# A change to a kernel

A Trainium2 kernel in raw Bass. Each change is traced through the code before it is run; then its result is given, and at the end why.

## The inputs

From the reference program:

~~~python
D_MODEL = 1024
BATCH = 1
SEQ = 1024
DEPTH = 2
CHUNK = 64
D_MIX = D_MODEL
M_HEADS = 4
M_HEAD_DIM = 128
M_WIDTH = M_HEADS * M_HEAD_DIM
CONV_K = 4
A_HEADS = 8
A_KV_HEADS = 2
A_HEAD_DIM = 64
A_WIDTH = A_HEADS * A_HEAD_DIM
A_KV_WIDTH = A_KV_HEADS * A_HEAD_DIM
WINDOW = 128
WIN_CHUNKS = WINDOW // CHUNK
ROPE_THETA = 10000.0
D_FF = 4 * D_MODEL
EPS = 1e-6
SPLIT_SIZES = (M_WIDTH, M_WIDTH, M_WIDTH, M_HEADS, M_HEADS, M_WIDTH, A_WIDTH, A_KV_WIDTH, A_KV_WIDTH)
P_IN = sum(SPLIT_SIZES)
kernel_name = 'hymba_mlstm_swa_block'
_drawn_inputs = setup_inputs
def setup_inputs(seed: int = 0) -> dict:
    key = jax.random.key(seed)
    ks = jax.random.split(key, 16)
    f32 = jnp.float32
    x = jax.random.normal(ks[0], (BATCH, SEQ, D_MODEL), f32)
    norm1_g = 1.0 + 0.02 * jax.random.normal(ks[1], (DEPTH, D_MODEL), f32)
    w_in = jax.random.normal(ks[2], (DEPTH, D_MODEL, P_IN), f32) * D_MODEL ** -0.5
    conv_w = jax.random.normal(ks[3], (DEPTH, CONV_K, 2 * M_WIDTH), f32) * CONV_K ** -0.5
    conv_b = 0.02 * jax.random.normal(ks[4], (DEPTH, 2 * M_WIDTH), f32)
    i_bias = 0.1 * jax.random.normal(ks[5], (DEPTH, M_HEADS), f32)
    f_bias = jnp.broadcast_to(jnp.linspace(3.0, 6.0, M_HEADS, dtype=f32), (DEPTH, M_HEADS)) + 0.1 * jax.random.normal(ks[6], (DEPTH, M_HEADS), f32)
    gate_b = jnp.concatenate([i_bias, f_bias], axis=-1)
    mlstm_norm_g = 1.0 + 0.02 * jax.random.normal(ks[7], (DEPTH, M_WIDTH), f32)
    q_norm_g = 1.0 + 0.02 * jax.random.normal(ks[8], (DEPTH, A_HEAD_DIM), f32)
    k_norm_g = 1.0 + 0.02 * jax.random.normal(ks[9], (DEPTH, A_HEAD_DIM), f32)
    sinks = 0.5 * jax.random.normal(ks[10], (DEPTH, A_HEADS), f32)
    w_out = jax.random.normal(ks[11], (DEPTH, D_MIX, D_MODEL), f32) * D_MIX ** -0.5
    norm2_g = 1.0 + 0.02 * jax.random.normal(ks[12], (DEPTH, D_MODEL), f32)
    w_ff1 = jax.random.normal(ks[13], (DEPTH, D_MODEL, D_FF), f32) * D_MODEL ** -0.5
    w_ff2 = jax.random.normal(ks[14], (DEPTH, D_FF, D_MODEL), f32) * D_FF ** -0.5
    return {'x': x, 'norm1_g': norm1_g, 'w_in': w_in, 'conv_w': conv_w, 'conv_b': conv_b,
            'gate_b': gate_b, 'mlstm_norm_g': mlstm_norm_g, 'q_norm_g': q_norm_g, 'k_norm_g': k_norm_g,
            'sinks': sinks, 'w_out': w_out, 'norm2_g': norm2_g, 'w_ff1': w_ff1, 'w_ff2': w_ff2}
def setup_inputs(seed=0):
    import zlib
    import numpy as np
    out = dict(_drawn_inputs(seed))
    spreads = {}
    factors = {'norm1_g': 3.334,
     'conv_b': 6.906,
     'mlstm_norm_g': 5.852,
     'q_norm_g': 8.0,
     'k_norm_g': 8.0,
     'sinks': 8.0}
    for name, (base, spread) in spreads.items():
        noise = np.random.default_rng([zlib.crc32(name.encode()), seed]).standard_normal(out[name].shape)
        drawn = base * np.exp(spread * noise) if base else spread * noise
        out[name] = __import__('jax').numpy.asarray(drawn.astype(out[name].dtype))
    for name, factor in factors.items():
        out[name] = (out[name] * factor).astype(out[name].dtype)
    return out
~~~

## The kernel

This version passes the check below. Parts that the changes do not touch are left out, as marked.

~~~python
import math
from contextlib import ExitStack
import concourse.bass as bass
from concourse import mybir
F32 = mybir.dt.float32
F32R = mybir.dt.float32r
BF16 = mybir.dt.bfloat16
ALU = mybir.AluOpType
ACT = mybir.ActivationFunctionType
AX = mybir.AxisListType
P = 128
D = 1024
S = 1024
DEPTH = 2
NT = S // P
KT = D // P
MH = 4
AH, KVH, DH = 8, 2, 64
TAPS = 4
FF = 4 * D
CH = FF // 256
EPS = 1e-6
UA, UB, UC, UF = 10, 12, 8, 4 * CH
U = UA + UB + UC + UF
GW = 258
# ... lines 26 to 29 left out
RING = 4
def trunk_kernel(nc, x, wtoken, wstream, rows, norm_g, cols, rope, consts, selector, out):
    LN_KAPPA = math.log(4.0 * math.sqrt(P))
    es = ExitStack()
    with es:
        def sem(name):
            return es.enter_context(nc.semaphore(name))
# ... lines 37 to 51 left out
        woh = wide_w("woh", [P, KT, D], F32R)
        wol = wide_w("wol", [P, KT, D], F32R)
        xs = Region(wide.at)("xs", [P, NT, D], F32)
        qk_r = Region(wide.at)
        qkT = qk_r("qkT", [P, NT, 2 * MH, P], F32)
        ring_r = Region(qk_r.at)
        raw = [ring_r(f"raw{s}", [P, 4 * GW], F32) for s in range(RING)]
# ... lines 59 to 65 left out
        ident = keep("ident", [P, P], F32)
# ... lines 67 to 119 left out
        gst = [tc(f"gst{b}", [P, MH, P], F32) for b in range(2)]
# ... lines 121 to 139 left out
        kTs = tr_("kTs", [P, MH, P], F32)
        kwn = tr_("kwn", [P, MH, P], F32)
        hn = tr_("hn", [P, MH, P], F32)
        mixf = tr_("mixf", [P, MH, P], F32)
# ... lines 144 to 152 left out
        ybuf = [tn(f"y{b}", [P, D], F32) for b in range(2)]
        junk = tn("junk", [P, D], F32)
        assert tn.at <= nc.sbuf_usable_end
        ps = es.enter_context(nc.psum_tensor("ps", [P, 8, 512], F32))
        G, SB, TB, OB = 0, 2, 4, 6
        zD = nc.dram_tensor("zD", [NT, P, ZW], F32, kind="Internal").ap()
        xD = nc.dram_tensor("xD", [NT, P, D], F32, kind="Internal").ap()
# ... lines 160 to 163 left out
        s_pass = sem("s_pass")
        s_x0 = [sem(f"s_x0{t}") for t in range(NT)]
        s_const = sem("s_const")
        s_par = sem("s_par")
        s_gain = sem("s_gain")
        s_raw = [sem(f"s_raw{s}") for s in range(RING)]
        w_hi, w_lo = sem("w_hi"), sem("w_lo")
        p_pe, p_act, p_dve, p_pool, p_sp = [sem(f"p_{n}") for n in ("pe", "act", "dve", "pool", "sp")]
        s_castb, s_half, s_mult = sem("s_castb"), sem("s_half"), sem("s_mult")
        n_ss, n_v, n_rs, n_y, n_tr, n_hi, n_lo = [sem(f"n_{n}") for n in ("ss", "v", "rs", "y", "tr", "hi", "lo")]
        s_spill = sem("s_spill")
        a_gN, a_abs, a_exp, a_ln, a_logf = [sem(f"a_{n}") for n in ("gN", "abs", "exp", "ln", "logf")]
        a_b, a_bN, a_aN, a_row, a_rz, a_del, a_scan = [sem(f"a_{n}") for n in ("b", "bN", "aN", "row", "rz", "del", "scan")]
        a_min, a_eM, a_eR, a_neg, a_mn, a_em, a_emN = [sem(f"a_{n}") for n in ("min", "eM", "eR", "neg", "mn", "em", "emN")]
        a_done, a_ev = sem("a_done"), sem("a_ev")
        a_out = [sem(f"a_out{b}") for b in range(4)]
        b_zq = [sem(f"b_zq{b}") for b in range(2)]
        b_gt = sem("b_gt")
        b_sq, b_ss, b_v10, b_rs, b_rc, b_rsn, b_add, b_rq = [sem(f"b_{n}") for n in ("sq", "ss", "v10", "rs", "rc", "rsn", "add", "rq")]
        b_v = [sem(f"b_v{b}") for b in range(2)]
        b_one = sem("b_one")
        b_qkt, b_qS, b_k, b_kp, b_sc, b_mx, b_nm, b_sk = [sem(f"b_{n}") for n in ("qkt", "qS", "k", "kp", "sc", "mx", "nm", "sk")]
        b_p, b_es, b_pt, b_pa, b_pd, b_pv, b_den, b_rd, b_ctx, b_ct, b_at = [
            sem(f"b_{n}") for n in ("p", "es", "pt", "pa", "pd", "pv", "den", "rd", "ctx", "ct", "at")]
        b_ao = [sem(f"b_ao{b}") for b in range(2)]
        b_go = [sem(f"b_go{b}") for b in range(2)]
# ... lines 190 to 196 stand in the diff
        c_ht, c_mix, c_mh, c_ml, c_op, c_x, c_ah, c_al = [sem(f"c_{n}") for n in ("ht", "mix", "mh", "ml", "op", "x", "ah", "al")]
        f_u, f_rel, f_uh, f_ub, f_ul, f_y, f_acc = [sem(f"f_{n}") for n in ("u", "rel", "uh", "ub", "ul", "y", "acc")]
        s_out = sem("s_out")
        PHASES = 4
        def alone(eng):
            eng.sem_inc(s_pass, 1)
# ... lines 203 to 210 left out
        def _(sp):
            def unit_a(l, n, slot):
                sp.wait_ge(w_lo, l * U + max(n + 1, RING))
                sp.dma_start(raw[slot][:], wtoken[l, n]).then_inc(s_raw[slot], 16)
            def unit(l, n, slot):
                sp.wait_ge(w_lo, l * U + (n + 1))
                sp.dma_start(raw[slot][:, 0:D], wstream[l, n - UA]).then_inc(s_raw[slot], 16)
            with sp.Fori(0, DEPTH) as l:
# ... lines 219 to 227 left out
                with sp.Fori(0, NT) as t:
                    sp.dma_start(xD[t], xs[:, t, :]).then_inc(s_spill, 16)
                for n in range(RING, UA):
# ... lines 231 to 237 left out
                for p in range(3):
                    unit(l, UA + p, (2 + p) % RING)
                sp.wait_ge(s_spill, (l + 1) * (16 * NT))
                barrier(sp, p_sp, (p_pe, p_act, p_dve, p_pool), l * PHASES + 1)
                def load_v(i, a, first):
                    sp.dma_start(v1[a][:, :, 0:DH], zD[i, :, ZA + 640:ZV].rearrange("p (g d) -> p g d", d=DH)).then_inc(b_v[a], 16)
                    sp.dma_start(v0[a][0:64, :, 0:DH], zD[i, 0:64, ZA + 640:ZV].rearrange("p (g d) -> p g d", d=DH)).then_inc(b_v[a], 16)
                    if not first:
                        sp.dma_start(v0[a][64:128, :, 0:DH], zD[i - 1, 64:128, ZA + 640:ZV].rearrange("p (g d) -> p g d", d=DH)
                                     ).then_inc(b_v[a], 16)
                def load_b(j, last):
                    if not last:
# ... lines 250 to 256 left out
                        for k in range(3):
                            s = (2 + k) % RING
                            sp.wait_ge(w_lo, l * U + (j * 3 + k) + (UA + RING + 1))
                            sp.dma_start(raw[s][:, 0:D], wstream[l, j * 3 + (k + 3)]).then_inc(s_raw[s], 16)
                        for a in range(2):
# ... lines 262 to 267 stand in the diff
                        sp.dma_start(gD[j, :, x * 512:(x + 1) * 512], acc[x][:]).then_inc(b_go[x], 16)
                load_v(0, 0, True)
                load_v(1, 1, False)
# ... lines 271 to 278 stand in the diff
                def load_c(j, first):
                    for p in range(2):
                        i = j * 2 + p
                        if not first:
                            sp.wait_ge(c_kv, l * NT + (i - 1))
                            sp.wait_ge(c_mix, l * NT + (i - 1))
# ... lines 285 to 289 left out
                                     ).then_inc(c_in[p], 16)
                        sp.dma_start(gst[p][:], gD[:, :, bass.ds(i * P, P)].rearrange("h p t -> p h t")
                                     ).then_inc(c_in[p], 16)
                        sp.dma_start(att[p][:], aD[i].rearrange("p (h d) -> p h d", h=MH)).then_inc(c_in[p], 16)
# ... lines 294 to 305 stand in the diff
                        sp.wait_ge(w_lo, l * U + (c * RING + k) + (UA + UB + UC + 1))
                        sp.dma_start(raw[(1 + k) % RING][:, 0:D], wstream[l, (c * RING + k) + (UB + UC)]
                                     ).then_inc(s_raw[(1 + k) % RING], 16)
                barrier(sp, p_sp, (p_pe, p_act, p_dve, p_pool), l * PHASES + 4)
# ... lines 310 to 314 left out
        slotC = [UC // RING] * RING
        slotF = [CH] * RING
        per_layer = [slotA[s] + slotB[s] + slotC[s] + slotF[s] for s in range(RING)]
        def landed(eng, l, slot, before, use):
            eng.wait_ge(s_raw[slot], (l * (16 * per_layer[slot]) + use * 16) + 16 * (before + 1))
        @block.scalar
        def _(act):
            def split_a(l, slot, before, use):
                landed(act, l, slot, before, use)
                nc.scalar.copy(whi[slot][:], raw[slot][:]).then_inc(w_hi, 1)
            def split_hi(l, slot, before, use, dst):
                landed(act, l, slot, before, use)
                nc.scalar.copy(dst, raw[slot][:, 0:D]).then_inc(w_hi, 1)
# ... lines 328 to 331 left out
            def norm_hi(nb, t):
                act.wait_ge(n_tr, nb * NT + (t + 1 + 2))
                bank = (TB, OB)[t % 2]
# ... lines 335 to 337 left out
            act.dma_start(ident[:], consts[0]).then_inc(s_const, 16)
# ... lines 339 to 344 left out
            nc.scalar.copy(identb[:], ident[:]).then_inc(s_castb, 1)
            nc.scalar.copy(maskb[:], zst[0][:, 0:P]).then_inc(s_castb, 1)
            with act.Fori(0, DEPTH) as l:
# ... lines 348 to 404 left out
                def step_b(j, last):
# ... lines 406 to 408 left out
                    def copy_q(a):
                        act.wait_ge(b_qkt, T[a] + 1)
                        act.wait_ge(b_sc, T[a] + 1)
                        nc.scalar.copy(qS[:], ps[:, TB, :]).then_inc(b_qS, 1)
# ... lines 413 to 434 left out
                    def copy_pT(a):
                        act.wait_ge(b_pt, T[a] + 2)
                        act.wait_ge(b_pv, T[a] + 1)
                        nc.scalar.copy(pT[:, 0:4, :].rearrange("p h k -> p (h k)"), ps[:, TB, :]).then_inc(b_pa, 1)
                    def store_ctx(a):
                        act.wait_ge(b_ct, T[a] + 1)
                        act.wait_ge(b_ao[1 - a], (l * 4 + j) * 16 + 16 * a + 1)
                        nc.scalar.copy(atb[:], ps[:, TB, :]).then_inc(b_at, 1)
                        act.wait_ge(b_at, T[a] + 2)
                        act.dma_start(aD[j * 2 + a], atb[:]).then_inc(b_ao[a], 16)
                    def split(k, jj):
                        s = (2 + k) % RING
                        act.wait_ge(b_g, l * 24 + jj * 6 + (2 * k + 2 - 6))
                        split_hi(l, s, slotA[s], jj, whi[s][:, 0:D])
# ... lines 449 to 453 left out
                    if not last:
                        split(0, j + 1)
                    copy_pT(1); ev_conv(2)
                    if not last:
# ... lines 458 to 460 left out
                    if not last:
# ... lines 462 to 466 left out
                step_b(0, False)
                with act.Fori(1, MH - 1) as j:
                    step_b(j, False)
                step_b(MH - 1, True)
# ... lines 471 to 480 stand in the diff
                    for h in range(MH):
                        e = nc.scalar.activation(pc[:, h, :], ps[:, SB, h * P:(h + 1) * P], ACT.Exp,
                                                 bias=aN[:, bass.ds(i * MH + h, 1)])
                    e.then_inc(c_p, 1)
# ... lines 485 to 500 stand in the diff
                    s = (1 + k) % RING
                    split_hi(l, s, slotA[s] + slotB[s] + slotC[s], 0, whi[s][:, 0:D])
                square(nb, 0); square(nb, 1)
                first_unit(0)
# ... lines 505 to 520 left out
                def split_f(c, k):
# ... lines 522 to 526 left out
                    split_hi(l, s, slotA[s] + slotB[s] + slotC[s], c, whi[s][:, 0:D])
                relu(0, 0); relu(0, 1)
                relu(0, 2); relu(0, 3)
                with act.Fori(1, CH) as c:
# ... lines 531 to 537 left out
        def _(pool):
            pool.sem_inc(w_lo, RING)
            nc.gpsimd.memset(half[:], -0.5).then_inc(s_half, 1)
            pool.wait_ge(s_half, 1)
            def lo(l, n, slot, hi_ap, lo_ap):
                pool.wait_ge(w_hi, l * U + n + 1)
                nc.gpsimd.tensor_tensor(lo_ap, raw[slot][:, 0:D], hi_ap.bitcast(F32), ALU.subtract).then_inc(w_lo, 1)
            def scale(nb, t):
                pool.wait_ge(n_ss, nb * NT + (t + 2))
                alone(pool)
                nc.gpsimd.tensor_scalar(ssA[:, t:t + 1], ssA[:, t:t + 1], 1.0 / D, EPS, ALU.mult, ALU.add).then_inc(n_v, 1)
# ... lines 549 to 562 left out
            with pool.Fori(0, DEPTH) as l:
                def tables(a, T, n):
                    pool.wait_ge(b_zq[a], n * 32 + 32)
                    pool.wait_ge(b_rc, T + 1)
                    for m in range(2):
                        g = rowp[:, m * DH:(m + 1) * DH].rearrange("p (a d) -> p a d", a=2)
                        cosb = ropeT[a][:, 0:32].unsqueeze(1).to_broadcast([P, 2, 32])
                        nc.gpsimd.tensor_tensor(gcs[a][:, m, 0, :].rearrange("p (a d) -> p a d", a=2), g, cosb, ALU.mult)
                        nc.gpsimd.tensor_tensor(gcs[a][:, m, 1, 0:32], rowp[:, m * DH + 32:m * DH + 64], ropeT[a][:, 64:96], ALU.mult)
                        e = nc.gpsimd.tensor_tensor(gcs[a][:, m, 1, 32:64], rowp[:, m * DH:m * DH + 32], ropeT[a][:, 32:64], ALU.mult)
                    e.then_inc(b_gt, 1)
                def swapped(a, T):
                    pool.wait_ge(b_gt, T + 1)
                    pool.wait_ge(b_add, T + 1)
                    for m, c0, nh in ((0, 0, AH), (1, 512, KVH)):
                        z3 = zq[a][:, c0:c0 + nh * DH].rearrange("p (h d) -> p h d", d=DH)
                        o3 = rsn[:, c0:c0 + nh * DH].rearrange("p (h d) -> p h d", d=DH)
                        for d0, d1 in ((0, 32), (32, 0)):
                            e = nc.gpsimd.tensor_tensor(
                                o3[:, :, d0:d0 + 32], z3[:, :, d1:d1 + 32],
                                gcs[a][:, m, 1, d0:d0 + 32].unsqueeze(1).to_broadcast([P, nh, 32]), ALU.mult)
                    e.then_inc(b_rsn, 1)
                def roots(a, T):
                    pool.wait_ge(b_ss, T + 1)
                    alone(pool)
                    nc.gpsimd.tensor_scalar(ssb[a][:], ssb[a][:], 1.0 / DH, EPS, ALU.mult, ALU.add).then_inc(b_v10, 1)
                    pool.wait_ge(b_v10, T + 1)
                    nc.gpsimd.tensor_tensor(rsb[a][:], ssb[a][:], half[:, 0:1].to_broadcast([P, 10]), ALU.pow).then_inc(b_rs, 1)
                def unit_a(n):
                    pool.wait_ge(w_hi, l * U + (n + 1))
                    nc.gpsimd.tensor_tensor(wlo[n % RING][:], raw[n % RING][:], whi[n % RING][:].bitcast(F32), ALU.subtract).then_inc(w_lo, 1)
                scales_and_units(l * 2, unit_a)
                for n in range(RING, UA):
# ... lines 596 to 600 left out
                lo(l, UA, 2, whi[2][:, 0:D], wlo[2][:, 0:D])
                lo(l, UA + 1, 3, whi[3][:, 0:D], wlo[3][:, 0:D])
                swapped(1, l * NT + 1)
                lo(l, UA + 2, 0, whi[0][:, 0:D], wlo[0][:, 0:D])
                barrier(pool, p_pool, (p_pe, p_sp, p_dve, p_act), l * PHASES + 1)
                def step_b(j, last):
                    if not (isinstance(j, int) and j == 0):
                        lo(l, j * 3 + (UA + 2), 0, whi[0][:, 0:D], wlo[0][:, 0:D])
                    if not last:
                        T, n = l * NT + (j * 2 + 2), l * 4 + j + 1
                        tables(0, T, n); tables(1, T + 1, n)
                        lo(l, j * 3 + (UA + 3), 2, whi[2][:, 0:D], wlo[2][:, 0:D])
                        swapped(0, T)
                        roots(0, T); roots(1, T + 1)
                        lo(l, j * 3 + (UA + 4), 3, whi[3][:, 0:D], wlo[3][:, 0:D])
                        swapped(1, T + 1)
                step_b(0, False)
                with pool.Fori(1, MH - 1) as j:
# ... lines 619 to 639 stand in the diff
                    for k in range(RING):
                        s = (1 + k) % RING
                        lo(l, c * 4 + (FB + k), s, whi[s][:, 0:D], wlo[s][:, 0:D])
                barrier(pool, p_pool, (p_pe, p_sp, p_dve, p_act), l * PHASES + 4)
        @block.tensor
        def _(pe):
            pe.sem_inc(n_tr, 2)
            for s_ in (b_sc, b_pt, b_pv):
                pe.sem_inc(s_, 1)
            pe.sem_inc(c_op, 2)
            def norm_t(nb, t):
                bank = (TB, OB)[t % 2]
                pe.wait_ge(n_y, nb * NT + (t + 1))
                pe.wait_ge(n_lo, nb * NT + (t + 1))
                for k in range(KT):
                    mm = pe.transpose(ps[:, bank + k // 4, (k % 4) * P:(k % 4) * P + P], ybuf[t % 2][:, k * P:(k + 1) * P], ident[:])
                mm.then_inc(n_tr, 1)
            def three(out_ap, pairs):
                n = 3 * len(pairs)
                c = 0
                for lh, ll, rh, rl in pairs:
                    for a, b in ((lh, rh), (lh, rl), (ll, rh)):
                        mm = pe.matmul(out_ap, a, b, start=(c == 0), stop=(c == n - 1))
                        c += 1
                return mm
            pe.wait_ge(s_const, 64)
            with pe.Fori(0, DEPTH) as l:
# ... lines 667 to 674 left out
                def group(g, s0):
                    pe.wait_ge(w_lo, l * U + g * 2 + (2 + RING))
# ... lines 677 to 680 left out
                pe.wait_ge(w_lo, l * U + (2 + RING))
# ... lines 682 to 689 left out
                def rows_t():
                    pe.wait_ge(a_aN, l + 1)
                    pe.wait_ge(n_lo, l * (2 * NT) + (NT + 2))
                    for t in range(NT):
                        pe.matmul(ps[0:MH, SB + t // 4, (t % 4) * P:(t % 4) * P + P], bN[:, t * MH:(t + 1) * MH], ident[:], start=True, stop=True)
                        mm = pe.matmul(ps[0:MH, TB + t // 4, (t % 4) * P:(t % 4) * P + P], aN[:, t * MH:(t + 1) * MH], ident[:], start=True, stop=True)
                    mm.then_inc(a_row, 1)
                def rows_m():
                    pe.wait_ge(a_neg, l + 1)
                    for t in range(NT):
                        mm = pe.matmul(ps[:, OB + 1, 64 + t * MH:64 + (t + 1) * MH], Mneg[:, t * P:(t + 1) * P], ident[0:MH, 0:MH], start=True, stop=True)
                    mm.then_inc(a_mn, 1)
# ... lines 702 to 709 left out
                def step_b(j):
                    T = [l * NT + j * 2, l * NT + (j * 2 + 1)]
                    H = l * 24 + j * 6
                    def big(x):
                        k3 = x // 2
                        s = (2 + k3) % RING
                        if x % 2 == 0:
                            pe.wait_ge(w_lo, l * U + j * 3 + (UA + k3 + 1 + RING))
                        pe.wait_ge(b_ev, H + (x + 1))
                        c = (x % 2) * 512
                        mm = three(ps[:, G + x % 2, :],
# ... lines 721 to 723 left out
                    def qk_t(a):
# ... lines 725 to 732 left out
                        for m in range(5):
                            mm = pe.transpose(ps[:, TB + m // 4, (m % 4) * P:(m % 4) * P + P],
                                              rq[:, m].rearrange("p a d -> p (a d)"), ident[:])
                        mm.then_inc(b_qkt, 1)
                    def scores(a):
# ... lines 738 to 741 left out
                        for h in range(AH):
# ... lines 743 to 745 left out
                            mm = pe.matmul(ps[64:128, SB + h // 4, m * P:(m + 1) * P], qS[b0:b0 + DH, m * P + 64:(m + 1) * P],
                                           kown[a][b0:b0 + DH, :], start=True, stop=True)
                        mm.then_inc(b_sc, 1)
                    def p_t(a):
# ... lines 750 to 757 left out
                        for h in range(AH):
                            mm = pe.transpose(ps[:, TB + h // 4, (h % 4) * P:(h % 4) * P + P], pr[:, h, :], ident[:])
                        mm.then_inc(b_pt, 1)
                    def pv(a):
# ... lines 762 to 768 left out
                        for h in range(AH):
                            o = (h % 4) * (DH + 2)
                            pe.matmul(ps[0:64, OB + h // 4, o:o + DH + 1], pT[:, h, 0:64], v0[a][:, h // 4, :], start=True, stop=True)
                            mm = pe.matmul(ps[64:128, OB + h // 4, o:o + DH + 1], pT[:, h, 64:128], v1[a][:, h // 4, :], start=True, stop=True)
                        mm.then_inc(b_pv, 1)
                    def c_t(a):
# ... lines 775 to 777 left out
                        for m in range(4):
                            mm = pe.transpose(ps[:, TB, m * P:(m + 1) * P], ctxb[:, m * P:(m + 1) * P], ident[:])
                        mm.then_inc(b_ct, 1)
# ... lines 781 to 786 left out
                with pe.Fori(0, MH) as j:
                    step_b(j)
                barrier(pe, p_pe, (p_act, p_sp, p_dve, p_pool), l * PHASES + 2)
                def project(T, p, n):
# ... lines 791 to 795 left out
                    mm = three(ps[:, G + n, :], [(mxh[p][:, k, :], mxl[p][:, k, :], woh[:, k, n * 512:(n + 1) * 512], wol[:, k, n * 512:(n + 1) * 512])
                                                     for k in range(KT)])
                    if n == 1:
                        mm.then_inc(c_op, 1)
                def step_c(j, p, first):
                    i = j * 2 + p
                    T = l * NT + i
                    if not first:
                        pe.wait_ge(c_up, T)
                    pe.matmul(ps[:, SB, :], identb[:], maskb[:].unsqueeze(1).to_broadcast([P, MH, P]), start=True, stop=False)
                    for h in range(MH):
                        pe.matmul(ps[:, SB, h * P:(h + 1) * P], sel[:, h * P:(h + 1) * P], Mneg[:, bass.ds(i * P, P)], start=False, stop=(h == MH - 1))
                    for h in range(MH):
# ... lines 809 to 820 stand in the diff
                    if not first:
                        project(T - 1, 1 - p, 0)
                    pe.wait_ge(c_qe, T + 1)
                    pe.wait_ge(c_wd, T + 1)
                    pe.wait_ge(c_in[p], (l * 4 + j) * 64 + 64)
                    pe.wait_ge(c_one, l * 2 + 2)
                    pe.wait_ge(c_z, l + 1)
                    if not first:
                        pe.wait_ge(c_up, T)
                        pe.wait_ge(c_hn, T)
                    for h in range(MH):
                        o = (h % 2) * (P + 2)
                        pe.matmul(ps[:, OB + h // 2, o:o + P + 1], qe[:, h, :], Cst[:, h, 0:P + 1], start=True, stop=False)
                        mm = pe.matmul(ps[:, OB + h // 2, o:o + P + 1], wd[:, h, :], vaug[p][:, h, 0:P + 1], start=False, stop=True)
                    mm.then_inc(c_num, 1)
                    pe.wait_ge(c_kw, T + 1)
                    pe.wait_ge(c_p, T + 1)
                    pe.wait_ge(c_scl, T + 1)
                    for h in range(MH):
                        o = (h % 2) * (P + 2)
                        mm = pe.matmul(ps[:, SB + h // 2, o:o + P + 1], kwn[:, h, :], vaug[p][:, h, 0:P + 1], start=True, stop=True)
                    mm.then_inc(c_kv, 1)
                    if not first:
                        project(T - 1, 1 - p, 1)
# ... lines 845 to 854 stand in the diff
                    step_c(j, 1, False)
                project(l * NT + (NT - 1), 1, 0)
                project(l * NT + (NT - 1), 1, 1)
                barrier(pe, p_pe, (p_act, p_sp, p_dve, p_pool), l * PHASES + 3)
                nb = l * 2 + 1
                FB = UA + UB + UC
                def hidden_quarter(q, a):
                    o = q * 256
                    mm = three(ps[:, (q // 2) * 2 + a, (q % 2) * 256:(q % 2) * 256 + 256],
                               [(whi[1 + a][:, k * P:(k + 1) * P], wlo[1 + a][:, k * P:(k + 1) * P], hTh[:, k, o:o + 256], hTl[:, k, o:o + 256])
                                for k in range(KT)])
                    if q % 2 == 1:
                        mm.then_inc(f_u, 1)
                def mlp(c, first):
                    if first:
# ... lines 870 to 873 left out
                        for q in range(4):
                            pe.wait_ge(n_lo, nb * NT + (2 * q + 2 + 2))
                            for a in range(2):
                                if q == 0:
                                    pe.wait_ge(w_lo, l * U + (FB + a + 1 + RING))
# ... lines 879 to 881 left out
                    else:
                        for k in range(4):
# ... lines 884 to 886 left out
                            if k < 2:
                                pe.wait_ge(w_lo, l * U + c * 4 + (FB + k + 1 + RING))
                            pe.wait_ge(f_ub, n - 3 + 2)
                            mm = three(ps[:, k, :],
                                       [(whi[s][:, q * P:(q + 1) * P], wlo[s][:, q * P:(q + 1) * P], hTh[:, q, o:o + 512], hTl[:, q, o:o + 512])
                                        for q in range(KT)])
                            mm.then_inc(f_u, 1)
                    pe.wait_ge(w_lo, l * U + c * 4 + (FB + 4 + RING))
                    for t in range(NT):
# ... lines 896 to 898 left out
                        for n in range(2):
                            y = l * (16 * CH) + c * 16 + (t * 2 + n)
                            pe.wait_ge(f_acc, y + 1)
                            mm = three(ps[:, 4 + (t * 2 + n) % 4, :],
                                           [(Uh[:, a, t * P:(t + 1) * P], Ul[:, a, t * P:(t + 1) * P],
                                             whi[(3 + a) % 4][:, n * 512:(n + 1) * 512], wlo[(3 + a) % 4][:, n * 512:(n + 1) * 512]) for a in range(2)])
                            mm.then_inc(f_y, 1)
# ... lines 906 to 910 left out
        def _(dve):
            V = nc.vector
            dve.sem_inc(n_lo, 2)
            dve.sem_inc(n_ss, 1)
            dve.sem_inc(a_ev, 2)
            for b in range(4):
                dve.sem_inc(a_out[b], 1)
            for s_ in (b_add, b_rq, b_cv, b_ctx, b_at, b_pa, b_pd, b_p, c_x):
                dve.sem_inc(s_, 1)
            for b in range(2):
                dve.sem_inc(b_ao[b], 1)
                dve.sem_inc(b_go[b], 1)
            for s_ in (b_si, b_ev, b_rc, b_den, f_ub):
                dve.sem_inc(s_, 2)
            dve.sem_inc(b_one, 1)
            dve.sem_inc(f_acc, 4)
            def scale(nb, t):
# ... lines 928 to 931 left out
                V.scalar_tensor_tensor(ybuf[t % 2][:], xs[:, t, :], rsA[:, t:t + 1], gB[:], ALU.mult, ALU.mult).then_inc(n_y, 1)
            def norm_lo(nb, t):
                bank = (TB, OB)[t % 2]
                dve.wait_ge(n_hi, nb * NT + (t + 1))
                V.tensor_tensor(hTl[:, :, t * P:(t + 1) * P], ps[:, bank:bank + 2, :].rearrange("p b (k c) -> p (b k) c", c=P),
                                hTh[:, :, t * P:(t + 1) * P].bitcast(F32), ALU.subtract).then_inc(n_lo, 1)
# ... lines 938 to 945 left out
            with dve.Fori(0, DEPTH) as l:
# ... lines 947 to 1024 left out
                def step_b(j, first, last):
# ... lines 1026 to 1028 left out
                    def keys(a):
# ... lines 1030 to 1033 left out
                        if first and a == 0:
                            V.tensor_copy(kw0[:, 64:128], ps[:, TB + 1, 0:64]).then_inc(b_kp, 1)
# ... lines 1036 to 1048 left out
                    def copy_pT(a):
                        dve.wait_ge(b_pt, T[a] + 2)
                        dve.wait_ge(b_pv, T[a] + 1)
                        V.tensor_copy(pT[:, 4:8, :].rearrange("p h k -> p (h k)"), ps[:, TB + 1, :]).then_inc(b_pd, 1)
                    def context(a):
# ... lines 1054 to 1063 left out
                        V.tensor_tensor(ctxb[:].rearrange("p (b h d) -> p b h d", b=2, d=DH), o4[:, :, :, 0:DH],
                                        rden[:].rearrange("p (b h) -> p b h", b=2).unsqueeze(3).to_broadcast([P, 2, 4, DH]), ALU.mult).then_inc(b_ctx, 1)
                    def conv(x):
# ... lines 1067 to 1075 left out
                        V.tensor_scalar(a_, st[:, 3 + o:3 + o + 512], w[3], bias, ALU.mult, ALU.add).then_inc(b_c1, 1)
                        dve.wait_ge(b_c1, W + (x + 1))
                        V.scalar_tensor_tensor(a_, st[:, 2 + o:2 + o + 512], w[2], a_, ALU.mult, ALU.add).then_inc(b_c2, 1)
                        dve.wait_ge(b_c2, W + (x + 1))
                        V.scalar_tensor_tensor(a_, st[:, 1 + o:1 + o + 512], w[1], a_, ALU.mult, ALU.add).then_inc(b_c3, 1)
                        dve.wait_ge(b_c3, W + (x + 1))
                        V.scalar_tensor_tensor(a_, st[:, o:o + 512], w[0], a_, ALU.mult, ALU.add).then_inc(b_cv, 1)
                    def silu(x):
# ... lines 1084 to 1086 left out
                        V.scalar_tensor_tensor(qkT[:, o:o + 4, hd, :], th[x % 2][:].rearrange("p (t c) -> p t c", c=P), 1.0,
                                               acc[x % 2][:].rearrange("p (t c) -> p t c", c=P), ALU.add, ALU.mult).then_inc(b_si, 1)
                    def gate(x):
                        dve.wait_ge(b_ev, H + (x + 1 + 2))
                        dve.wait_ge(b_si, H + (x + 1))
                        V.tensor_scalar(acc[x % 2][:], th[x % 2][:], 1.0, pcol[:, bass.ds(j + 40, 1)], ALU.add, ALU.mult).then_inc(b_gs, 1)
                        dve.wait_ge(b_gs, (l * 4 + j) * 2 + (x - 3))
                        dve.sem_inc(b_si, 1)
# ... lines 1095 to 1101 left out
                    if not last:
                        ssq(0, T[0] + 2)
                    silu(2); conv(3)
                    if not last:
                        ssq(1, T[1] + 2)
                    silu(3); gate(4)
                    if not last:
# ... lines 1109 to 1111 left out
                with dve.Fori(1, MH - 1) as j:
                    step_b(j, False, False)
                step_b(MH - 1, False, True)
                barrier(dve, p_dve, (p_act, p_sp, p_pe, p_pool), l * PHASES + 2)
                for b in range(2):
# ... lines 1117 to 1128 stand in the diff
                    V.tensor_copy(scl[:].unsqueeze(2), ps[:, SB + 1, :].rearrange("p (h c) -> p h c", c=P)[:, :, P - 1:P]).then_inc(c_scl, 1)
                    V.tensor_tensor(qe[:], ps[:, SB + 1, :].rearrange("p (h c) -> p h c", c=P), qkT[:, i, 0:MH, :], ALU.mult).then_inc(c_qe, 1)
                    dve.wait_ge(c_st, T + 1)
                    dve.wait_ge(c_p, T + 1)
                    V.tensor_tensor(wd[:], ps[:, TB, :].rearrange("p (h c) -> p h c", c=P), pc[:], ALU.mult).then_inc(c_wd, 1)
                    dve.wait_ge(c_kt, T + 1)
                    V.tensor_tensor(kwn[:], ps[:, TB + 1, :].rearrange("p (h c) -> p h c", c=P), pc[:, :, P - 1:P].to_broadcast([P, MH, P]), ALU.mult).then_inc(c_kw, 1)
# ... lines 1136 to 1139 left out
                    V.scalar_tensor_tensor(dm[:], dn[:], -1.0, dn[:], ALU.mult, ALU.max).then_inc(c_dm, 1)
# ... lines 1141 to 1145 left out
                    V.tensor_tensor(r2[:], rr[:], rr[:], ALU.mult).then_inc(c_r2, 1)
                    dve.wait_ge(c_r2, T + 1)
                    dve.wait_ge(c_sq, T + 1)
                    V.tensor_tensor(vv[:], r2[:], ssc[:], ALU.mult).then_inc(c_vv, 1)
                    dve.wait_ge(c_kv, T + 1)
                    for h in range(MH):
                        o = (h % 2) * (P + 2)
                        e = V.scalar_tensor_tensor(Cst[:, h, 0:P + 1], Cst[:, h, 0:P + 1], scl[:, h:h + 1],
                                                   ps[:, SB + h // 2, o:o + P + 1], ALU.mult, ALU.add)
                    e.then_inc(c_up, 1)
                    dve.wait_ge(c_rs, T + 1)
                    V.scalar_tensor_tensor(fsc[:], rr[:], 0.5, rsc[:], ALU.mult, ALU.mult).then_inc(c_f, 1)
                    dve.wait_ge(c_f, T + 1)
                    if not first:
# ... lines 1160 to 1183 stand in the diff
                def mlp(c):
                    for k in range(4):
                        n = l * (4 * CH) + c * 4 + k
                        b = k % 2
                        dve.wait_ge(f_rel, n + 1)
                        V.tensor_tensor(ubf[b][:], ps[:, k, :], rel[b][:], ALU.mult).then_inc(f_ub, 1)
                        dve.wait_ge(f_ub, n + 1 + 2)
                        dve.wait_ge(f_uh, n + 1)
                        V.tensor_tensor(Ul[:, k % 2, (k // 2) * 512:(k // 2) * 512 + 512], ubf[b][:],
                                        Uh[:, k % 2, (k // 2) * 512:(k // 2) * 512 + 512].bitcast(F32), ALU.subtract).then_inc(f_ul, 1)
# ... lines 1194 to 1197 left out
                with dve.Fori(0, CH) as c:
                    mlp(c)
                barrier(dve, p_dve, (p_act, p_sp, p_pe, p_pool), l * PHASES + 4)
def kernel(**inputs):
# ... lines 1202 to 1214 left out
    token = np.concatenate([win[:, :, m3:m3 + 8], win[:, :, aq:aq + 768], win[:, :, 1024:m3], np.zeros((L, D, ZW - ZV - 512), np.float32)], axis=2)
# ... lines 1216 to 1219 left out
    units.append(wout.reshape(L, KT, P, D))
    for c in range(CH):
        units += [channel_unit(wf1, c * 256), channel_unit(wf1, c * 256 + P)]
        units.append(wf2[:, c * 256:(c + 1) * 256].reshape(L, 2, P, D))
    wstream = np.ascontiguousarray(np.concatenate(units, axis=1))
# ... lines 1225 to 1246 left out
~~~

## The check

Each version is built for the chip and then run in the instruction-level simulator with its race detector on. The run must end, and the outputs must be finite and agree with the reference within bounds. A version can fail by a data race, a semaphore race, a deadlock, NaN or inf, wrong values, a read of memory that it has not written, or a refusal by the build. The simulator fills memory that was never written with NaN and refuses most reads of bytes that still belong to an earlier tile.

## Change 1, to the kernel above

~~~diff
--- before.py
+++ after.py
@@ -190,7 +190,7 @@
         b_g, b_ev, b_c1, b_c2, b_c3, b_cv, b_th, b_si, b_gs, b_pad = [
             sem(f"b_{n}") for n in ("g", "ev", "c1", "c2", "c3", "cv", "th", "si", "gs", "pad")]
         c_in = [sem(f"c_in{b}") for b in range(2)]
-        c_one, c_z = sem("c_one"), sem("c_z")
+        c_one, c_z, c_wl = sem("c_one"), sem("c_z"), sem("c_wl")
         c_bc, c_st, c_kt, c_ks, c_p, c_qe, c_wd, c_kw, c_scl = [sem(f"c_{n}") for n in ("bc", "st", "kt", "ks", "p", "qe", "wd", "kw", "scl")]
         c_num, c_kv, c_up, c_dn, c_dm, c_dx, c_rr, c_r2, c_vv, c_sq, c_v2, c_rs, c_f, c_hn = [
             sem(f"c_{n}") for n in ("num", "kv", "up", "dn", "dm", "dx", "rr", "r2", "vv", "sq", "v2", "rs", "f", "hn")]
@@ -262,6 +262,9 @@
                             sp.wait_ge(b_pv, l * NT + j * 2 + (a + 2))
                             alone(sp)
                             load_v(j * 2 + (a + 2), a, False)
+                    else:
+                        for k in range(RING):
+                            unit(l, UA + UB + k, (1 + k) % RING)
                     for x in range(2):
                         sp.wait_ge(b_gs, (l * 4 + j) * 2 + (x + 1))
                         alone(sp)
@@ -271,8 +274,6 @@
                 with sp.Fori(0, MH - 1) as j:
                     load_b(j, False)
                 load_b(MH - 1, True)
-                for k in range(RING):
-                    unit(l, UA + UB + k, (1 + k) % RING)
                 for b in range(2):
                     sp.wait_ge(b_go[b], (l + 1) * 64 + 1)
                 barrier(sp, p_sp, (p_pe, p_act, p_dve, p_pool), l * PHASES + 2)
@@ -294,12 +295,18 @@
                         sp.dma_start(xt[p][:], xD[i]).then_inc(c_in[p], 16)
                 load_c(0, True)
                 for k in range(RING, UC):
-                    unit(l, UA + UB + k, (1 + k) % RING)
+                    if k < 6:
+                        sp.wait_ge(w_lo, l * U + (UA + UB + k + 1))
+                    else:
+                        sp.wait_ge(c_wl, l * 4 + (k - 5))
+                    sp.dma_start(raw[(1 + k) % RING][:, 0:D], wstream[l, UB + k]).then_inc(s_raw[(1 + k) % RING], 16)
                 with sp.Fori(1, NT // 2) as j:
                     load_c(j, False)
                 sp.dma_start(gB[:], norm_g[l, 1].partition_broadcast(P)).then_inc(s_gain, 16)
+                sp.wait_ge(w_lo, l * U + (UA + UB + RING + 4))
+                sp.wait_ge(c_wl, l * 4 + 4)
                 for k in range(RING):
-                    unit(l, UA + UB + UC + k, (1 + k) % RING)
+                    sp.dma_start(raw[(1 + k) % RING][:, 0:D], wstream[l, UB + UC + k]).then_inc(s_raw[(1 + k) % RING], 16)
                 barrier(sp, p_sp, (p_pe, p_act, p_dve, p_pool), l * PHASES + 3)
                 with sp.Fori(1, CH) as c:
                     for k in range(RING):
@@ -471,10 +478,10 @@
                 for b in range(2):
                     act.wait_ge(b_ao[b], (l + 1) * 64 + 1)
                 barrier(act, p_act, (p_pe, p_sp, p_dve, p_pool), l * PHASES + 2)
-                for k in range(UC):
+                def split_out(k):
                     s = (1 + k) % RING
                     split_hi(l, s, slotA[s] + slotB[s], k // RING, woh[:, k, :])
-                def step_c(j, p):
+                def decays(j, p):
                     i = j * 2 + p
                     T = l * NT + i
                     act.wait_ge(c_bc, T + 1)
@@ -485,16 +492,28 @@
                     act.wait_ge(c_in[p], (l * 4 + j) * 64 + 64)
                     act.wait_ge(c_op, T + 1)
                     nc.scalar.copy(mxh[p][:, 4:8, :], att[p][:]).then_inc(c_ah, 1)
+                def squares(j, p):
+                    T = l * NT + j * 2 + p
                     act.wait_ge(c_dn, T + 1)
                     for h in range(MH):
                         o = (h % 2) * (P + 2)
                         e = nc.scalar.activation(sqj[:, h, :], ps[:, OB + h // 2, o:o + P], ACT.Square, accum_out=ssc[:, h:h + 1])
                     e.then_inc(c_sq, 1)
+                def mix_hi(j, p):
+                    T = l * NT + j * 2 + p
                     act.wait_ge(c_mix, T + 1)
                     nc.scalar.copy(mxh[p][:, 0:4, :], mixf[:]).then_inc(c_mh, 1)
-                with act.Fori(0, NT // 2) as j:
-                    step_c(j, 0)
-                    step_c(j, 1)
+                for k in range(4):
+                    split_out(k)
+                decays(0, 0)
+                split_out(4); split_out(5)
+                squares(0, 0)
+                split_out(6); split_out(7)
+                mix_hi(0, 0)
+                decays(0, 1); squares(0, 1); mix_hi(0, 1)
+                with act.Fori(1, NT // 2) as j:
+                    for p in range(2):
+                        decays(j, p); squares(j, p); mix_hi(j, p)
                 barrier(act, p_act, (p_pe, p_sp, p_dve, p_pool), l * PHASES + 3)
                 nb = l * 2 + 1
                 def first_unit(k):
@@ -619,21 +638,30 @@
                     step_b(j, False)
                 step_b(MH - 1, True)
                 barrier(pool, p_pool, (p_pe, p_sp, p_dve, p_act), l * PHASES + 2)
-                for k in range(UC):
+                def lo_out(k):
                     lo(l, UA + UB + k, (1 + k) % RING, woh[:, k, :], wol[:, k, :])
-                def step_c(j, p):
+                def att_lo(j, p):
                     T = l * NT + (j * 2 + p)
                     pool.wait_ge(c_ah, T + 1)
                     nc.gpsimd.tensor_tensor(mxl[p][:, 4:8, :], att[p][:], mxh[p][:, 4:8, :].bitcast(F32), ALU.subtract).then_inc(c_al, 1)
+                def scale_c(j, p):
+                    T = l * NT + (j * 2 + p)
                     pool.wait_ge(c_vv, T + 1)
                     alone(pool)
                     nc.gpsimd.tensor_scalar(vv[:], vv[:], 1.0 / P, EPS, ALU.mult, ALU.add).then_inc(c_v2, 1)
                     pool.wait_ge(c_v2, T + 1)
                     nc.gpsimd.tensor_tensor(rsc[:], vv[:], half[:, 0:MH], ALU.pow).then_inc(c_rs, 1)
-                with pool.Fori(0, NT // 2) as j:
-                    step_c(j, 0)
-                    step_c(j, 1)
+                lo_out(0); lo_out(1)
+                att_lo(0, 0)
+                lo_out(4); lo_out(5)
+                scale_c(0, 0)
+                att_lo(0, 1); scale_c(0, 1)
+                with pool.Fori(1, NT // 2) as j:
+                    for p in range(2):
+                        att_lo(j, p); scale_c(j, p)
                 barrier(pool, p_pool, (p_pe, p_sp, p_dve, p_act), l * PHASES + 3)
+                for _ in range(4):
+                    pool.sem_inc(w_lo, 1)
                 FB = UA + UB + UC
                 scales_and_units(l * 2 + 1, lambda k: lo(l, FB + k, (1 + k) % RING, whi[(1 + k) % RING][:, 0:D], wlo[(1 + k) % RING][:, 0:D]))
                 with pool.Fori(1, CH) as c:
@@ -809,12 +837,11 @@
                         mm = pe.matmul(ps[:, SB + 1, h * P:(h + 1) * P], sel[:, h * P:(h + 1) * P], eRow[:, bass.ds(i * P, P)], start=True, stop=True)
                     mm.then_inc(c_bc, 1)
                     pe.wait_ge(c_ks, T + 1)
-                    if not first:
-                        pe.wait_ge(c_mix, T)
-                        pe.wait_ge(c_kw, T)
                     for h in range(MH):
                         mm = pe.matmul(ps[:, TB, h * P:(h + 1) * P], kTs[:, h, :], qkT[:, i, h, :], start=True, stop=True)
                     mm.then_inc(c_st, 1)
+                    if not first:
+                        pe.wait_ge(c_mix, T)
                     for h in range(MH):
                         mm = pe.transpose(ps[:, TB + 1, h * P:(h + 1) * P], kTs[:, h, :], ident[:])
                     mm.then_inc(c_kt, 1)
@@ -845,10 +872,11 @@
                     pe.wait_ge(c_hn, T + 1)
                     pe.wait_ge(c_wd, T + 1)
                     for h in range(MH):
-                        mm = pe.transpose(ps[:, TB, h * P:(h + 1) * P], hn[:, h, :], ident[:])
+                        mm = pe.transpose(ps[:, TB + 1, h * P:(h + 1) * P], hn[:, h, :], ident[:])
                     mm.then_inc(c_ht, 1)
                 step_c(0, 0, True)
-                pe.wait_ge(w_lo, l * U + (UA + UB + UC + RING))
+                pe.wait_ge(w_lo, l * U + (UA + UB + RING + 4))
+                pe.wait_ge(c_wl, l * 4 + 4)
                 step_c(0, 1, False)
                 with pe.Fori(1, NT // 2) as j:
                     step_c(j, 0, False)
@@ -1117,12 +1145,15 @@
                     V.memset(vaug[b][:, :, P:P + 1], 1.0).then_inc(c_one, 1)
                 V.memset(Cst[:], 0.0).then_inc(c_z, 1)
                 dve.wait_ge(c_z, l + 1)
-                def step_c(j, p, first):
+                def lo_out(k):
+                    dve.wait_ge(w_hi, l * U + (UA + UB + k + 1))
+                    V.tensor_tensor(wol[:, k, :], raw[(1 + k) % RING][:, 0:D], woh[:, k, :].bitcast(F32), ALU.subtract).then_inc(c_wl, 1)
+                def step_c(j, p, first, last):
                     i = j * 2 + p
                     T = l * NT + i
-                    if not first:
-                        dve.wait_ge(c_kt, T)
-                    V.tensor_copy(kTs[:], qkT[:, i, MH:2 * MH, :]).then_inc(c_ks, 1)
+                    if first:
+                        V.tensor_copy(kTs[:], qkT[:, i, MH:2 * MH, :]).then_inc(c_ks, 1)
+                        lo_out(2); lo_out(3)
                     dve.wait_ge(c_bc, T + 1)
                     if not first:
                         dve.wait_ge(c_num, T)
@@ -1160,24 +1191,30 @@
                         dve.wait_ge(c_ht, T)
                     V.tensor_tensor(hn[:].rearrange("p (b h) c -> p b h c", b=2), dd[:, :, :, 0:P],
                                     fsc[:].rearrange("p (b h) -> p b h", b=2).unsqueeze(3).to_broadcast([P, 2, 2, P]), ALU.mult).then_inc(c_hn, 1)
-                    if not first:
-                        residual(T - 1, j, p)
+                    if first:
+                        lo_out(6); lo_out(7)
                     dve.wait_ge(c_ht, T + 1)
                     dve.wait_ge(c_in[p], (l * 4 + j) * 64 + 64)
                     if not first:
                         dve.wait_ge(c_mh, T)
-                    V.tensor_tensor(mixf[:], ps[:, TB, :].rearrange("p (h c) -> p h c", c=P), gst[p][:], ALU.mult).then_inc(c_mix, 1)
+                    V.tensor_tensor(mixf[:], ps[:, TB + 1, :].rearrange("p (h c) -> p h c", c=P), gst[p][:], ALU.mult).then_inc(c_mix, 1)
+                    if not last:
+                        V.tensor_copy(kTs[:], qkT[:, i + 1, MH:2 * MH, :]).then_inc(c_ks, 1)
                     dve.wait_ge(c_mh, T + 1)
                     V.tensor_tensor(mxl[p][:, 0:4, :], mixf[:], mxh[p][:, 0:4, :].bitcast(F32), ALU.subtract).then_inc(c_ml, 1)
+                    if not first:
+                        residual(T - 1, j, p)
                 def residual(Tp, j, p):
                     dve.wait_ge(c_op, Tp + 3)
                     i1 = (j * 2 + p) - 1
                     V.tensor_tensor(xs[:, i1, :], ps[:, G:G + 2, :].rearrange("p b c -> p (b c)"), xt[1 - p][:], ALU.add).then_inc(c_x, 1)
-                step_c(0, 0, True)
-                step_c(0, 1, False)
-                with dve.Fori(1, NT // 2) as j:
-                    step_c(j, 0, False)
-                    step_c(j, 1, False)
+                step_c(0, 0, True, False)
+                step_c(0, 1, False, False)
+                with dve.Fori(1, NT // 2 - 1) as j:
+                    step_c(j, 0, False, False)
+                    step_c(j, 1, False, False)
+                step_c(NT // 2 - 1, 0, False, False)
+                step_c(NT // 2 - 1, 1, False, True)
                 residual(l * NT + (NT - 1), NT // 2, 0)
                 barrier(dve, p_dve, (p_act, p_sp, p_pe, p_pool), l * PHASES + 3)
                 norm_f(l)
~~~

### Trace

1. The hunks in order.
- Semaphore `c_wl` is new.
- SP: the four C unit loads move into `load_b(MH-1, True)`, ahead of its `b_gs` waits. Loads k=4..7 wait on `w_lo` or `c_wl`. The first F loads wait on both.
- ACT: `step_c` splits into `decays`, `squares` and `mix_hi`, with `split_out(0..7)` woven in.
- Pool: it keeps `lo_out` 0, 1, 4, 5 and adds four bare `w_lo` increments after barrier 3.
- PE: the `c_mix` wait moves after the `c_st` matmuls, the `c_kw` wait goes, `hn` transposes go to TB+1, and the gate before `step_c(0, 1)` changes.
- DVE: it takes `lo_out` 2, 3, 6, 7. The `kTs` copy comes one tile early, `mixf` reads TB+1, `residual` moves to the end of the step, and the last steps are peeled.

2. Does early C loading hit a raw slot in use? C units k=0..3 use slots 1,2,3,0. Their last users are A unit 9 and B units 9,10,11. `unit` waits for `w_lo >= l*U + 22 + k + 1`. With RING pre-added, k=1 needs 20 units done (B9), k=2 needs 21 (B10) and k=3 needs 22 (B11). Each matches. B11's `lo` opens Pool's `step_b(MH - 1, True)`. The final gD stores now wait behind these loads, but j=3 has no `load_v` and no later gate uses `acc`. No cycle shows in the printed lines.

3. `w_lo` arithmetic, l=0. Entering C it is 4+22=26, and `lo_out(0)` makes 27. SP k=4 waits for 22+5=27 and takes slot 1 (C0). k=5 waits for 28, slot 2 (C1). k=6 waits for `c_wl>=1`, slot 3, freed by `lo_out(2)`. k=7 waits for 2, slot 0, freed by `lo_out(3)`. `lo_out(5)` brings `w_lo` to 30, and PE and SP wait for 22+4+4=30. `c_wl>=4` covers units 2,3,6,7. Indices: old n-UA gives UB+k and UB+UC+k, the same as the new ones.

4. Can the four bare increments race with engine-attached ones? SP waits for 30 before joining barrier 3, so `lo_out(5)` has completed before Pool proceeds. The increments give 31..34. SP's c=1,k=0 wait is 30+5=35, and PE's first F wait is 30+0+1+4=35. No printed wait is met by a bare increment. The first F `lo` supplies 35. The layer sum is 10+12+4+4+64=94=U, so layer 1 starts correctly. Barrier lines are left out, but their use of all five `p_` semaphores is printed.

5. Does the woven order deadlock in the first tile?
- ACT splits 0..3, whose loads were issued in phase B. DVE copies `kTs` and does `lo_out(2)`, `(3)` on `w_hi` 25 and 26.
- PE posts `c_bc` before needing `c_ks`. ACT `decays` follows, with `c_op` preset to 2.
- SP's k=4,5 loads need only Pool's `lo_out(0)`, `(1)`, ahead of `att_lo`. ACT splits 4,5 and Pool subtracts them before `scale_c`.
- DVE posts `c_dn` without any of these, and `squares` answers. ACT then splits 6,7, whose loads need only `c_wl` 1 and 2.
- DVE gets `c_rs`, writes `hn`, runs `lo_out(6)`, `(7)`, then waits for `c_ht`, which PE posts on `c_hn`. `mix_hi` follows split 7, and DVE waits for `c_mh` only after `c_mix`.
Everything advances, and PE's gate of 30 and `c_wl` 4 is reached without tile 1.

6. New DVE operands: `raw` F32, `woh` bitcast to F32, output `wol` F32R. Both inputs start at partition 0, all are in SBUF, and the form matches `norm_lo`. `woh[:, k, :]` is written by ACT before its `w_hi` increment. Old contents in that region are fenced by barrier 2.

7. Bank TB after the removed waits. Tile T's `kTs.q` product overwrites TB, last read by `wd` of T-1. PE already executed `pe.wait_ge(c_wd, T + 1)` in the previous step, which is that read. The `c_kw` wait guarded `kwn`'s read of TB+1, and the preceding step waited for `pe.wait_ge(c_kw, T + 1)` before `c_kv`. Covered for T=1, a middle trip and T=7.

8. Bank TB+1 now serves two results. Within a tile, key transposes write, `kwn` reads, then `hn` transposes write. PE has waited for this tile's `c_kw` before `c_kv`, hence before the `hn` write. `mixf` reads after `c_ht`, and the next key transposes follow `pe.wait_ge(c_mix, T)`. The next TB write is in bank 4 and `mixf` reads bank 5; the Trainium skill's PSUM page makes collisions a matter of one bank and quadrant.

9. Early `kTs`: the copy for tile i+1 overwrites what PE reads for tile i. DVE waited for `dve.wait_ge(c_kt, T + 1)` before `kwn`, and `c_kt` closes PE's second read; `c_st` was waited for too. Increment count: one at the first tile plus seven from tiles 0..6, so 8 per layer. PE's `c_ks >= T+1` at T=1 sees 2. The loop runs j=1,2, giving i+1 up to 6; peeled tile 6 copies index 7 and tile 7 none.

10. `xs` and `qkT` both begin at `wide.at`, with 4096 bytes per tile in each. `residual(T-1)` writes the bytes of `qkT` tile T-1. At the end of step T, its readers (`c_st`, `qe`, the early `kTs`) are finished. Tile T+1 is read just before and does not overlap.

11. Does the later `residual` stall or expose anything? In step T it waits for `c_op >= T+2`, that is project T-1, which PE finishes before the `hn` transposes of T. PE's project of T in step T+1 then finds G free via `c_x`; its exact waits are left out. `mxl[p][:, 0:4]` used to be written after that `c_op` wait. Now `c_mh` of T follows ACT's `act.wait_ge(c_op, T + 1)` in `decays`, which means project T-2, the last reader of parity p, is done. A chain through ACT therefore closes it.

12. `xt[p]` reload: lines 285-289 are left out. The printed `c_mix` value i-1 could not have covered the old residual of i-2 in step i-1 either, so it supplies no order lost by this move. If the unseen wait is on `c_x`, SP's load of tile i needs residual i-2, which ends step i-1, before tile i needs it. `gst` is read only by `mixf`, covered by `c_mix`.

13. Weighing: slots, counts, banks and the start-up order all close. The riskiest new access is the `hn` transpose into TB+1 over `kwn`'s operand, closed by `pe.wait_ge(c_kw, T + 1)`; next comes the `mxl` write, closed through `c_mh`. The remaining doubt lies in unseen waits of `load_c` and `project`. The forecast is that the version passes.

Verdict before the run: it passes the check (chance of passing: 88 in 100).

### Result

The version passed the check.

## Why change 1 passed

A near version failed with a semaphore race:

~~~text
SemaphoreRace: Pool (I-2511) increments semaphore 117:w_lo from 28 to 30 and is not ordered after SP (I-7091)'s wait for it >= 27, which can be met by Pool (I-2505) (incremented it to 27) and also by this update: on hardware the wait may pass after either.
~~~

From that version to this one:

~~~diff
--- before.py
+++ after.py
@@ -296,10 +296,16 @@
                 load_c(0, True)
                 for k in range(RING, UC):
-                    unit(l, UA + UB + k, (1 + k) % RING)
+                    if k < 6:
+                        sp.wait_ge(w_lo, l * U + (UA + UB + k + 1))
+                    else:
+                        sp.wait_ge(c_wl, l * 4 + (k - 5))
+                    sp.dma_start(raw[(1 + k) % RING][:, 0:D], wstream[l, UB + k]).then_inc(s_raw[(1 + k) % RING], 16)
                 with sp.Fori(1, NT // 2) as j:
                     load_c(j, False)
                 sp.dma_start(gB[:], norm_g[l, 1].partition_broadcast(P)).then_inc(s_gain, 16)
+                sp.wait_ge(w_lo, l * U + (UA + UB + RING + 4))
+                sp.wait_ge(c_wl, l * 4 + 4)
                 for k in range(RING):
-                    unit(l, UA + UB + UC + k, (1 + k) % RING)
+                    sp.dma_start(raw[(1 + k) % RING][:, 0:D], wstream[l, UB + UC + k]).then_inc(s_raw[(1 + k) % RING], 16)
                 barrier(sp, p_sp, (p_pe, p_act, p_dve, p_pool), l * PHASES + 3)
                 with sp.Fori(1, CH) as c:
@@ -635,7 +641,4 @@
                 def lo_out(k):
                     lo(l, UA + UB + k, (1 + k) % RING, woh[:, k, :], wol[:, k, :])
-                def pass_on(n):
-                    pool.wait_ge(c_wl, l * 4 + n)
-                    pool.sem_inc(w_lo, 2)
                 def att_lo(j, p):
                     T = l * NT + (j * 2 + p)
@@ -650,9 +653,7 @@
                     nc.gpsimd.tensor_tensor(rsc[:], vv[:], half[:, 0:MH], ALU.pow).then_inc(c_rs, 1)
                 lo_out(0); lo_out(1)
-                pass_on(2)
                 att_lo(0, 0)
                 lo_out(4); lo_out(5)
                 scale_c(0, 0)
-                pass_on(4)
                 att_lo(0, 1); scale_c(0, 1)
                 with pool.Fori(1, NT // 2) as j:
@@ -660,4 +661,6 @@
                         att_lo(j, p); scale_c(j, p)
                 barrier(pool, p_pool, (p_pe, p_sp, p_dve, p_act), l * PHASES + 3)
+                for _ in range(4):
+                    pool.sem_inc(w_lo, 1)
                 FB = UA + UB + UC
                 scales_and_units(l * 2 + 1, lambda k: lo(l, FB + k, (1 + k) % RING, whi[(1 + k) % RING][:, 0:D], wlo[(1 + k) % RING][:, 0:D]))
@@ -873,5 +876,6 @@
                     mm.then_inc(c_ht, 1)
                 step_c(0, 0, True)
-                pe.wait_ge(w_lo, l * U + (UA + UB + UC + RING))
+                pe.wait_ge(w_lo, l * U + (UA + UB + RING + 4))
+                pe.wait_ge(c_wl, l * 4 + 4)
                 step_c(0, 1, False)
                 with pe.Fori(1, NT // 2) as j:
~~~

The easiest break is `w_lo` counting work done by two engines. SP waits for 27 before reloading slot 1, and that must mean Pool's `lo_out(0)` has finished.

The near version let Pool pass DVE's work on with `pool.wait_ge(c_wl, l * 4 + n)` and `pool.sem_inc(w_lo, 2)`. DVE's `lo_out(2)` and `lo_out(3)` wait only for `w_hi`, so this bare increment was ordered neither after SP's wait nor after completion of Pool's own subtractions. The message names it: 28 to 30 against the wait `>= 27`. The PSUM page says the sequencer waits only for dispatch of earlier engine instructions, so the increment may land while `lo_out(0)` still reads `raw[1]`. Harm on the chip is likely, not run.

Here, between 26 and 30, only Pool's four subtractions raise `w_lo`. DVE's units are waited for on `c_wl`. The four bare increments follow barrier 3, which SP and PE join only after `w_lo` at 30 and `c_wl` at `l * 4 + 4`. They reach 34, while the first MLP waits ask for 35.

The rule, that an increment which a wait did not count but by which the wait can also be met races when it is ordered neither after the wait nor after the increments that the wait counted, fits the message; the dispatch fact comes from the skill page.

The trace in hindsight. The forecast was right. Steps 3 and 4 decided it: 26 on entry, 27 and 28 for SP's loads, 30 after `lo_out(5)`, 31 to 34 from the bare increments, 35 for the first MLP waits. The recount agrees, as do 94 units per layer and eight `c_ks` increments. Steps 11 and 12 leaned on left-out lines of `project` and `load_c`; the pass settles those doubts for the simulator only. Step 4 could not see the barrier's body or all of `scales_and_units`.

To carry over. When units counted by one semaphore are split between two engines, check that no bare increment passing on the other engine's work is ordered neither after an earlier wait on that semaphore nor after the increments that the wait counted; a separate count, topped up only after a barrier that every waiter has joined, kept this case sound.
